# A change to a kernel

A Trainium2 kernel in Tile. Each change is traced through the code before it is run; then its result is given, and at the end why.

## The inputs

From the reference program:

~~~python
D_MODEL = 1024
BATCH = 1
SEQ = 512
DEPTH = 2
N_META = 16
MLA_HEADS = 8
Q_LORA = 384
KV_LORA = 256
QK_NOPE = 64
QK_ROPE = 32
V_HEAD = 64
ROPE_THETA = 10000.0
Q_BLOCK = 128
HG_HEADS = 4
HG_KDIM = 128
HG_VDIM = 128
HG_CHUNK = 64
D_FF = 2816
EPS = 1e-6
NEG_BIG = -1e30
F_MIN = 1e-20
MLA_WIDTH = MLA_HEADS * V_HEAD
HG_FWIDTH = HG_HEADS * HG_KDIM
HG_WIDTH = HG_HEADS * HG_VDIM
IN_SPLITS = (Q_LORA, KV_LORA, QK_ROPE, HG_FWIDTH, HG_FWIDTH, HG_WIDTH, HG_WIDTH, D_MODEL, D_MODEL)
D_IN = sum(IN_SPLITS)
DEPTH_2 = 1
SSM_WIDTH = D_MODEL // 2
SSM_GROUP = 16
SSM_GROUPS = SSM_WIDTH // SSM_GROUP
SSM_STATE = 64
N_HEADS = 8
HEAD_DIM = 64
ATTN_WIDTH = N_HEADS * HEAD_DIM
KV_DIM = HEAD_DIM
IDX_HEADS = 4
IDX_DIM = 64
INDEX_TOPK = 256
N_BRANCH = 2
D_FF_2 = -(-8 * D_MODEL // (3 * 256)) * 256
RMS_EPS = 1e-6
DT_MIN = 1e-3
DT_MAX = 1e-1
IN_SIZES = (SSM_WIDTH, ATTN_WIDTH, KV_DIM, KV_DIM, IDX_HEADS * IDX_DIM, IDX_DIM, IDX_HEADS, N_BRANCH * D_MODEL)
def setup_inputs(seed=0):
    out = dict(first_inputs(seed))
    for name, value in second_inputs(seed + 1).items():
        if name != "x":
            out[name + "_2"] = value
    return out
def setup_inputs(seed=0):
    import zlib
    import numpy as np
    out = dict(_drawn_inputs(seed))
    spreads = {}
    factors = {'ffn1_norm': 3.308,
     'mix_norm': 3.058,
     'q_norm': 8.0,
     'kv_norm': 8.0,
     'hg_lb_raw': 2.827,
     'hg_norm': 4.759,
     'ffn2_norm': 3.972,
     'norm1_g_2': 4.723,
     'A_re_2': 64.0,
     'A_im_2': 36.392,
     'log_dt_2': 36.976,
     'B_re_2': 51.296,
     'B_im_2': 51.168,
     'C_re_2': 51.352,
     'C_im_2': 51.816,
     'b_glu_2': 44.317,
     'q_norm_g_2': 8.0,
     'k_norm_g_2': 8.0,
     'idx_k_norm_g_2': 7.672,
     'norm2_g_2': 3.569}
    for name, (base, spread) in spreads.items():
        noise = np.random.default_rng([zlib.crc32(name.encode()), seed]).standard_normal(out[name].shape)
        drawn = base * np.exp(spread * noise) if base else spread * noise
        out[name] = __import__('jax').numpy.asarray(drawn.astype(out[name].dtype))
    for name, factor in factors.items():
        out[name] = (out[name] * factor).astype(out[name].dtype)
    return out
~~~

## The kernel

This version passes the check below. Parts that the changes do not touch are left out, as marked.

~~~python
import math
import numpy as np
import concourse.bass as bass
import concourse.tile as tile
from concourse import mybir
F32 = mybir.dt.float32
F32R = mybir.dt.float32r
U8 = mybir.dt.uint8
AF = mybir.ActivationFunctionType
OP = mybir.AluOpType
PSUM = bass.MemoryType.PSUM
D = 1024
KT = D // 128
SEQ = 512
META = 16
L = SEQ + META
DEPTH = 2
MLA_HEADS = 8
HG_HEADS = 4
D_FF = 2816
NJ = D_FF // 128
EPS = 1e-6
# ... lines 23 to 29 stand in the diff
TWO_PI = (6.28125, 0.0019350051879882812, 3.019916e-07)
PI_IN = 3.1415925
def _ktile(w):
    k, m = w.shape
    return w.reshape(k // 128, 128, m).transpose(1, 0, 2)
def chunk_table():
# ... lines 36 to 40 left out
    def ffn(tag, l, gate, up, down):
# ... lines 42 to 46 left out
        for t, (j0, j1) in enumerate(THIRDS):
# ... lines 48 to 50 left out
    for l in range(DEPTH):
# ... lines 52 to 55 left out
        swap = np.concatenate([rot[16:], rot[:16]])
        add(f"kpe{l}", KT, 128, cols("w_in", l, 640 + np.concatenate([rot, rot, rot, swap])))
        for m in range(3):
            add(f"cq{l}.{m}", KT, 128, cols("w_in", l, 128 * m + r))
        for j in range(HG_HEADS):
            for i, n in enumerate("qfig"):
# ... lines 62 to 99 left out
    def two(key0, i0, key1, i1):
        p0, p1 = cols(key0, 0, i0), cols(key1, 0, i1)
        return lambda a: np.concatenate([p0(a), p1(a)], axis=1)
# ... lines 103 to 113 left out
for _l in range(DEPTH):
    for _n, _k in (("ffn1_norm", 8), ("mix_norm", 8), ("q_norm", 3), ("kv_norm", 2), ("hg_norm", 1), ("ffn2_norm", 8)):
        GAINS[_n, _l] = (sum(k for _, k in GAINS.values()), _k)
for _n, _l, _k in (("final_norm", None, 8), ("norm1_g_2", 0, 8), ("norm2_g_2", 0, 8), ("b_glu_2", 0, 4),
                   ("q2", 0, 1), ("kk2", 0, 1)):
    GAINS[_n, _l] = (sum(k for _, k in GAINS.values()), _k)
NG = sum(k for _, k in GAINS.values())
def pack(a):
    out = {}
    xt = a["x"][0].T.reshape(KT, 128, SEQ).transpose(1, 0, 2)
    mt = a["meta_tokens"].T.reshape(KT, 128, META).transpose(1, 0, 2)
    out["x"] = np.concatenate([xt, mt], axis=2)
    w = np.zeros((len(CHUNKS), 128, 1024), np.float32)
# ... lines 127 to 129 left out
    pairs = {"q2": ("q_norm_g_2", "q_norm_g_2"), "kk2": ("idx_k_norm_g_2", "k_norm_g_2")}
    def gain(n, l):
        if n in pairs:
            return np.concatenate([a[k][l] for k in pairs[n]])
        return a[n] if l is None else a[n][l]
    out["gains"] = np.concatenate([gain(n, l).reshape(-1, 128).T for n, l in GAINS], axis=1)
# ... lines 136 to 138 left out
    ldt = np.repeat(a["log_dt_2"][0][:, None], 64, axis=1)
    out["s5a"] = np.stack([states(t)[:, :, 0] for t in (a["A_re_2"][0], a["A_im_2"][0], ldt)], axis=1)
    out["s5b"] = np.stack([states(t) for t in (a["B_re_2"][0], a["B_im_2"][0],
                                               a["C_re_2"][0].transpose(0, 2, 1), a["C_im_2"][0].transpose(0, 2, 1))], axis=1)
# ... lines 143 to 145 left out
    return {k: np.ascontiguousarray(v) for k, v in out.items()}
def constants():
    c = {}
    pos = np.concatenate([META + np.arange(SEQ), np.arange(META)]).astype(np.float32)
    inv = np.float32(10000.0) ** (-np.arange(16, dtype=np.float32) / np.float32(16))
    ang = pos[None, :] * inv[:, None]
    cos, sin = np.cos(ang).astype(np.float32), np.sin(ang).astype(np.float32)
# ... lines 153 to 162 stand in the diff
    c["reset"] = reset
    row = np.concatenate([np.arange(8)[::-1], 1 + np.arange(8), np.arange(8), np.arange(64), np.arange(64) > 0])
    c["steps"] = np.broadcast_to(row.astype(np.float32), (128, len(row)))
    half = np.arange(128) // 64
    c["halves"] = (half[:, None] == half[None, :]).astype(np.float32)
    return c
PLAIN = (AF.Copy, AF.Identity, AF.Square, AF.Relu, AF.Abs)
class Scalar:
    def __init__(self, tc):
        self.tc, self.e, self.last = tc, tc.nc.scalar, None
    def chain(self, i):
        i = i.ins
        if self.last is not None:
            self.tc.add_manual_dep(i, self.last.name, mybir.DependencyInfo(mybir.DependencyClass.NoSync, mybir.DependencyReason.DATA),
                                   reason="tables")
        self.last = i
    def activation(self, out, in_, func, **kw):
        i = self.e.activation(out, in_, func, **kw)
        if func not in PLAIN:
# ... lines 182 to 187 stand in the diff
        self.cost, self.fn, self.chunks = cost, fn, tuple(chunks)
def weave(*lists):
    totals = [max(sum(i.cost for i in x), 1e-9) for x in lists]
    at, done, out = [0] * len(lists), [0.0] * len(lists), []
    while True:
# ... lines 193 to 199 left out
        out.append(it)
class Kernel:
# ... lines 202 to 204 left out
    def __init__(self, ctx, tc, ins, out):
        self.tc, self.nc, self.ins, self.out = tc, tc.nc, ins, out
        self.sc = Scalar(tc)
        self.slots = ctx.enter_context(tc.tile_pool(name="slots", bufs=1))
        self.cst = ctx.enter_context(tc.tile_pool(name="cst", bufs=1))
        self.wp = ctx.enter_context(tc.tile_pool(name="wp", bufs=1))
        self.small = ctx.enter_context(tc.tile_pool(name="small", bufs=4))
        self.dram = ctx.enter_context(tc.tile_pool(name="dram", bufs=1, space=bass.MemoryType.DRAM))
        psum = ctx.enter_context(tc.tile_pool(name="psum", bufs=1, space=PSUM))
# ... lines 214 to 218 left out
    def bank(self):
        self.uid += 1
        self.banks += 1
        return self.psum.tile([128, 512], F32, tag="bank", bufs=8, name=f"bank_{self.uid}")
    def alloc(self, name, dt=F32, n=L):
        i = self.free_slots.pop(0)
        if self.N_SLOT - len(self.free_slots) > self.peak:
            self.peak, self.peak_at = self.N_SLOT - len(self.free_slots), name
        self.uid += 1
        t = self.slots.tile([128, n], dt, tag=f"s{i}", name=f"{name}_{self.uid}")
        self.slot_of = getattr(self, "slot_of", {})
        self.slot_of[id(t)] = (i, t)
        return t
    def free(self, *ts):
        for t in ts:
            i, _ = self.slot_of.pop(id(t))
            self.free_slots.append(i)
    def add(self, cost, fn, chunks=()):
        self.prog.append(Item(cost, fn, chunks))
    def run(self):
# ... lines 239 to 242 left out
        def dma(i):
            idx, nk, m, _ = CHUNKS[order[i]]
            t = self.wp.tile([128, 1024], F32, tag=f"raw{i % self.RAW}", name=f"raw_{i}")
            self.nc.sync.dma_start(t[:, :nk * m], self.ins["w"][idx, :, :nk * m])
            raws[i] = t
        def split(i):
# ... lines 249 to 253 left out
            self.sc.activation(hi[:, :n], t[:, :n], AF.Copy)
            e = self.nc.vector if i % 3 == 0 and order[i].split(".")[0] not in BUSY else self.nc.gpsimd
            e.tensor_tensor(lo[:, :n], t[:, :n], hi[:, :n].bitcast(F32), op=OP.subtract)
# ... lines 257 to 265 left out
                    n_dma += 1
        def load():
            nonlocal n_dma
            dma(n_dma)
# ... lines 270 to 275 stand in the diff
        for it in self.prog:
            if it.chunks:
                ahead(used + self.H)
                used += len(it.chunks)
            it.fn()
    def mm3(self, ps, w, x, k, wk, cols, start, stop, m=128):
# ... lines 282 to 284 left out
        for p, (c0, c1) in zip(ps, cols):
            mm(p, hi[:, wk, :m], xh[k][:, c0:c1], start=start, stop=False)
            mm(p, hi[:, wk, :m], xl[k][:, c0:c1], start=False, stop=False)
            mm(p, lo[:, wk, :m], xh[k][:, c0:c1], start=False, stop=stop)
    def accum(self, n):
        cols = [(0, 264), (264, 528)] if n == L else [(0, n)]
        return [self.bank()[:, :c1 - c0] for c0, c1 in cols], cols
    def fl(self, x):
        return x.bitcast(F32)
    def split_x(self, src, n, name, scale=None, lo="gpsimd"):
        nc = self.nc
        h, l = self.alloc(name + "h", F32R), self.alloc(name + "l", F32R)
        if scale is None:
            self.sc.activation(h[:, :n], src[:, :n], AF.Copy)
            getattr(nc, lo).tensor_tensor(l[:, :n], src[:, :n], self.fl(h[:, :n]), op=OP.subtract)
        else:
            self.sc.activation(h[:, :n], src[:, :n], AF.Copy, scale=scale)
            nc.vector.scalar_tensor_tensor(l[:, :n], src[:, :n], scale, self.fl(h[:, :n]), op0=OP.mult, op1=OP.subtract)
        return h, l
    def ln_exp(self):
        self.sc.preload_act_table_set("natural_log_exp_and_others")
# ... lines 306 to 312 stand in the diff
        v = self.alloc("var")
# ... lines 314 to 321 stand in the diff
        return r
    def rsqrt(self, r, v, n):
        nc = self.nc
        self.ln_exp()
        self.sc.activation(r[:, :n], v[:, :n], AF.Ln)
        self.sc.activation(r[:, :n], r[:, :n], AF.Exp, scale=-0.5)
# ... lines 328 to 331 left out
    def prep(self, m, n, gname, l, st):
        nc = self.nc
        h = self.h[m]
        xh, xl = self.split_x(h, n, "x", scale=self.gain(gname, l, m))
        st["xh"].append(xh)
        st["xl"].append(xl)
        sq = self.alloc("sq")
        self.sc.activation(sq[:, :n], h[:, :n], AF.Square)
        if m == 0:
            st["sum"] = sq
        else:
            nc.vector.tensor_tensor(st["sum"][:, :n], st["sum"][:, :n], sq[:, :n], op=OP.add)
            self.free(sq)
    def prep_end(self, n, st):
        if "R" in st:
# ... lines 347 to 353 stand in the diff
        g = {}
        def scaled(t, ps, cols):
            for p, (a, b) in zip(ps, cols):
                nc.vector.tensor_tensor(t[:, a:b], p, st["R"][:, a:b], op=OP.mult)
# ... lines 358 to 363 left out
        def evac_up(j, pu, cols, t, s):
# ... lines 365 to 368 left out
            self.sc.activation(gh[:, :n], t[:, :n], AF.Copy)
            nc.vector.tensor_tensor(gl[:, :n], t[:, :n], self.fl(gh[:, :n]), op=OP.subtract)
# ... lines 371 to 431 left out
    def dense(self, name, n, evac, st, nk=KT, k0=0, m=128, x=None, done=None, chunk=True):
        items = []
        segs = [(0, 264), (264, 528)] if n == L else [(0, n)]
        step = 2 if n == L else 1
        for i, (a, b) in enumerate(segs):
            at = {}
            for ka in range(0, nk, step):
                def fn(a=a, b=b, at=at, ks=range(ka, min(ka + step, nk)), last=i == len(segs) - 1):
                    if ks[0] == 0:
                        at["ps"] = self.bank()[:m, :b - a]
# ... lines 442 to 445 left out
                    if ks[-1] == nk - 1:
                        if not x:
                            self.prep_end(L, st)
# ... lines 449 to 451 left out
                items.append(Item(min(step, nk - ka) * 3 * 0.00042 * (b - a), fn, [name] if i == 0 and ka == 0 and chunk else []))
        return items
    def times_r(self, S, st, key, rows=128, steps=None):
        def evac(bk, a, b):
            if key not in S:
                S[key] = self.alloc(key.replace(".", "_"))
            if steps:
                self.nc.vector.tensor_tensor(S[key][:, :b].rearrange("p (j c) -> p c j", j=steps),
                                             bk.rearrange("p (c j) -> p c j", j=steps),
                                             st["R"][:, :b].rearrange("p (c j) -> p c j", j=steps), op=OP.mult)
            else:
                self.nc.vector.tensor_tensor(S[key][:rows, a:b], bk, st["R"][:rows, a:b], op=OP.mult)
        return evac
    def attention(self, units, geom, q, k, bias, sc, values, put):
        nc = self.nc
        U = {}
        def s_pass(u):
# ... lines 469 to 488 stand in the diff
            ri = self.small.tile([128, 1], F32, name="ri")
            nc.vector.reciprocal(ri[:n], sm[:n])
            U[u] = (p, ri)
        def t_pass(u):
            h, qt = units[u]
            c0, n, nb, meta = geom(qt)
            p, ri = U[u]
            ps = self.bank()
# ... lines 497 to 506 stand in the diff
                else:
                    self.sc.activation(d, s, AF.Copy)
            if nb:
                cp(pt[:, :128 * nb], ps[:, :128 * nb])
            if meta:
                cp(ptm[:, :n], pm)
            self.free(p)
            U[u] = (pt, ptm, ri)
        def o_pass(u):
            h, qt = units[u]
            c0, n, nb, meta = geom(qt)
            pt, ptm, ri = U.pop(u)
            bk = self.bank()[:n, :64]
            for b in range(nb):
                nc.tensor.matmul(bk, pt[:, 128 * b:128 * b + n], values(b, h), start=b == 0, stop=b == nb - 1 and not meta)
            if meta:
                nc.tensor.matmul(bk, ptm[:, :n], values(4, h), start=nb == 0, stop=True)
            nc.vector.tensor_scalar(put(h, qt)[:n, 64 * (h % 2):64 * (h % 2) + 64], bk, ri[:n], None, op0=OP.mult)
            if pt is not None:
                self.free(pt)
        n = len(units)
        items = []
        def width(u):
            _, _, nb, meta = geom(units[u][1])
            return 128 * nb + META * meta
        for t in range(n + 2):
            if t < n:
                items.append(Item(0.0017 * width(t) + 0.1, lambda t=t: s_pass(t)))
            if 0 <= t - 1 < n:
                items.append(Item(0.00085 * width(t - 1) + 0.1, lambda t=t: t_pass(t - 1)))
            if 0 <= t - 2:
                items.append(Item(0.00088 * width(t - 2) + 0.1, lambda t=t: o_pass(t - 2)))
        return items
    def meta_tile(self, name):
        return self.small.tile([META, 128], F32, name=name, bufs=2)
    def o_turn(self, o, om, n):
        nc = self.nc
        ot = self.alloc("ot")
        ps = self.bank()
        for qt in range(4):
            nc.tensor.transpose(ps[:, 128 * qt:128 * qt + 128], o[:, 128 * qt:128 * qt + 128], self.ident)
        self.sc.activation(ot[:, :SEQ], ps, AF.Copy)
        if n == L:
            pm = self.bank()
# ... lines 551 to 553 left out
    def gate_items(self, tag, n, S, st):
        items = []
# ... lines 556 to 560 left out
    def merge(self, tag, n, S, st, nxt):
# ... lines 562 to 606 left out
        def drop_x():
            self.free(st.pop("R"), *st.pop("xh"), *st.pop("xl"))
# ... lines 609 to 613 left out
    def split_y(self, S, key, src, n):
        S[key] = ([], [])
        for j in range(4):
            t = S.pop((src, j))
            hh, ll = self.split_x(t, n, key)
            S[key][0].append(hh)
            S[key][1].append(ll)
            self.free(t)
    def mixer(self, l, st, nxt):
        nc = self.nc
        nq = L if l == 0 else SEQ
        qts = ([4] if l == 0 else []) + [0, 1, 2, 3]
        S = {}
# ... lines 627 to 629 left out
            return self.times_r(S, st, key)
        def low_rank(name, count, gname, n, width):
            items = []
            for m in range(count):
# ... lines 634 to 645 stand in the diff
                    nc.vector.scalar_tensor_tensor(c[:, :n], c[:, :n], self.gain(gname, l, m), r[:, :n],
                                                   op0=OP.mult, op1=OP.mult)
                    hh, ll = self.split_x(c, n, name)
                    hs.append(hh)
                    ls.append(ll)
# ... lines 651 to 653 left out
            return items, Item(1.0, norm)
        def kpe_evac(bk, a, b):
            if "kr" not in S:
                S["kr"] = self.alloc("kr")
# ... lines 658 to 666 stand in the diff
            hs, ls = S["ckv"]
            hi, lo = self.split_of[f"v{l}"]
            vs = []
            for b in range(5):
                c0, nt = (128 * b, 128) if b < 4 else (SEQ, META)
                bk = self.bank()[:nt, :512]
                for k in range(2):
                    for i, (x, w) in enumerate(((hs, hi), (ls, hi), (hs, lo))):
                        nc.tensor.matmul(bk, x[k][:, c0:c0 + nt], w[:, k, :], start=k == 0 and i == 0, stop=k == 1 and i == 2)
                t = self.alloc(f"v{b}")
                self.sc.activation(t[:nt, :512], bk, AF.Copy)
                vs.append(t)
            S["v"] = vs
        def qk_items(j):
            items = []
            name = f"qk{l}.{j}"
            def q_evac(h):
                def evac(bk, a, b):
# ... lines 685 to 688 left out
                    nc.vector.tensor_tensor(q[0:96, a:b], bk[0:96], self.rope[0:96, a:b], op=OP.mult)
                    nc.vector.tensor_tensor(t[64:96, a:b], bk[96:128], self.rope[96:128, a:b], op=OP.mult)
                    nc.gpsimd.tensor_tensor(q[64:96, a:b], q[64:96, a:b], t[64:96, a:b], op=OP.add)
                return evac
            def k_evac(bk, a, b):
                for i in range(2):
                    h = 2 * j + i
# ... lines 696 to 702 stand in the diff
                             done=lambda h=h: self.free(S.pop(("qt", h))))
                items += part
            items += dense(name, L, k_evac, chunk=False, nk=2, k0=6, x=lambda: S["ckv"])
            return items
        def att_items(j):
# ... lines 708 to 714 stand in the diff
                if ("o", j) not in S:
                    S["o", j] = (self.alloc("o"), self.meta_tile("om") if l == 0 else None)
                o, om = S["o", j]
                return o[:, 128 * qt:128 * qt + 128] if qt < 4 else om
            def finish():
                o, om = S.pop(("o", j))
                S["ot", j] = self.o_turn(o, om, nq)
# ... lines 722 to 725 left out
            items = self.attention(units, geom, lambda h: S["q", h][0:96], lambda h: S["k", h][0:96], bias, 96 ** -0.5,
                                   values, put)
            return items + [Item(0.6, finish)]
        def hg_dense(j):
            items = []
            for n, w in (("f", L), ("i", L), ("q", nq), ("g", nq)):
                items += dense(f"h{n}{l}.{j}", w, times_r(f"z{n}.{j}"))
            return items
        XS = {j: {} for j in range(HG_HEADS)}
        def hg_start(j):
# ... lines 736 to 738 left out
            self.sc.activation(t[:, :L], zf[:, :L], AF.Sigmoid)
            k = self.alloc("k")
            self.sc.activation(k[:, :L], zf[:, :L], AF.Sigmoid, scale=-1.0)
            t2 = self.alloc("t2")
            self.sc.activation(t2[:, :nq], zq[:, :nq], AF.Sigmoid)
            t3 = self.alloc("t3")
            self.sc.activation(t3[:, :nq], zg[:, :nq], AF.Sigmoid)
            if l > 0:
                nc.vector.tensor_scalar(t[:, :L], t[:, :L], self.olb[:, j:j + 1], self.lb1[:, j:j + 1], op0=OP.mult, op1=OP.add)
                nc.vector.tensor_scalar(k[:, :L], k[:, :L], self.olb[:, j:j + 1], None, op0=OP.mult)
            nc.vector.tensor_scalar(t[:, :L], t[:, :L], F_MIN, None, op0=OP.max)
            self.sc.preload_act_table_set("natural_log")
            self.sc.activation(t[:, :L], t[:, :L], AF.Ln)
            nc.vector.tensor_tensor_scan(zf[:, :L], self.reset[:, :L], t[:, :L], 0.0, op0=OP.mult, op1=OP.add)
# ... lines 753 to 756 left out
        def hg_items(j):
            X = XS[j]
            def trans(src, key, real):
# ... lines 760 to 766 left out
                pm = self.bank() if real == 4 else ps[:, 384:512]
# ... lines 768 to 774 left out
            def state_in():
# ... lines 776 to 788 left out
                self.sc.activation(qh[:, :SEQ], b[:, :SEQ], AF.Exp)
                nc.gpsimd.tensor_tensor(qh[:, :SEQ], qh[:, :SEQ], X["q"][:, :SEQ], op=OP.mult)
                X.update(kh=e, eb=eb, qh=qh)
            def k_tok():
                trans(X["kh"], "kt", 3)
                self.free(X.pop("kh"))
            def states():
                kt, km = X.pop("kt")
                vt, vm = X["vt"]
                bk7 = self.bank()
                nc.tensor.matmul(bk7[:, 384:512], km, vm, start=True, stop=True)
                for c in range(3):
                    nc.tensor.matmul(bk7[:, 128 * c:128 * c + 128], kt[:, 128 * c:128 * c + 128],
                                     vt[:, 128 * c:128 * c + 128], start=True, stop=True)
                s = self.alloc("st", n=SEQ)
# ... lines 804 to 807 left out
                self.free(kt)
                X["s"] = s
                a = self.alloc("A", n=SEQ)
                nc.gpsimd.memset(a[:, :SEQ], 0.0)
                X["a"] = a
                if l == 0:
                    am = self.small.tile([META, META], F32, name="am")
                    nc.gpsimd.memset(am, 0.0)
                    X["am"] = am
            def el(i):
                h = LEVELS[i]
                n = L if l == 0 and h <= 8 else SEQ
                b, q, k = X["b"], X["q"], X["k"]
                d = self.alloc("X")
                def view(t):
                    return t[:, :n].rearrange("p (s two h) -> p s two h", two=2, h=h)
                bv, dv = view(b), view(d)
                nc.gpsimd.tensor_tensor(dv, bv, bv[:, :, 0:1, h - 1:h].to_broadcast([128, n // (2 * h), 2, h]), op=OP.subtract)
                self.sc.activation(dv[:, :, 1, :], dv[:, :, 1, :], AF.Exp)
# ... lines 827 to 833 stand in the diff
                h = LEVELS[i] if i < len(LEVELS) else 0
                two = max(1, 64 * (h > 0) // max(h, 1))
                nq2 = 64 if h else 128
                meta = l == 0 and h <= 8
                def second(t):
                    return t.rearrange("p (s two h) -> p s two h", two=2, h=h)[:, :, 1, :] if h else t
                for c in range(4):
                    sl = slice(128 * c, 128 * c + 128)
                    if h == 64:
                        nc.tensor.matmul(ps[:64, 64 * c:64 * c + 64], lhs[:, 128 * c:128 * c + 64],
                                         rhs[:, 128 * c + 64:128 * c + 128], start=True, stop=True)
                    else:
                        nc.tensor.matmul(ps[:, nq2 * c:nq2 * c + nq2], lhs[:, sl], second(rhs[:, sl]), start=True, stop=True)
                if h == 64:
                    nc.vector.tensor_copy(a[:64, :SEQ].rearrange("p (c t) -> p c t", c=4)[:, :, 64:],
                                          ps[:64, :256].rearrange("p (c t) -> p c t", c=4))
                elif h:
                    nc.vector.copy_predicated(a[:, :SEQ].rearrange("p (c s two h) -> p c s two h", c=4, two=2, h=h)[:, :, :, 1, :],
                                              second(self.lmask[:, i, :])[:, None].to_broadcast([128, 4, two, h]),
                                              ps[:, :256].rearrange("p (c s h) -> p c s h", c=4, h=h))
                else:
                    nc.vector.copy_predicated(a[:, :SEQ].rearrange("p (c t) -> p c t", c=4),
                                              self.lmask[:, i:i + 1, :].to_broadcast([128, 4, 128]),
                                              ps.rearrange("p (c t) -> p c t", c=4))
                if meta:
                    m = META // 2 if h else META
                    pm = (ps[:META, 256:256 + m] if h else self.bank()[:META, :m])
                    nc.tensor.matmul(pm, lhs[:, SEQ:L], second(rhs[:, SEQ:L]), start=True, stop=True)
                    if h:
# ... lines 863 to 875 stand in the diff
                bk7 = self.bank()
                for c in range(4):
                    sl = slice(128 * c, 128 * c + 128)
                    nc.tensor.matmul(bk7[:, sl], vt[:, sl], a[:, sl], start=True, stop=False)
                    nc.tensor.matmul(bk7[:, sl], s[:, sl], qh[:, sl], start=False, stop=True)
                o = self.alloc("ho")
                nc.vector.tensor_copy(o[:, :SEQ], bk7[:, :SEQ])
                if l == 0:
                    pm = self.bank()
                    nc.tensor.matmul(pm[:, :META], vm, X.pop("am"), start=True, stop=True)
                    nc.vector.tensor_copy(o[:, SEQ:L], pm[:, :META])
                self.free(a, s, qh, vt)
                sq = self.alloc("sq")
                self.sc.activation(sq[:, :nq], o[:, :nq], AF.Square)
                nc.gpsimd.tensor_tensor(o[:, :nq], o[:, :nq], X["g"][:, :nq], op=OP.mult)
                self.free(X.pop("g"))
# ... lines 892 to 898 stand in the diff
            items = [Item(0.8, v_tok), Item(1.5, lambda: (el(0), state_in())), Item(1.5, lambda: el(1)),
# ... lines 900 to 906 stand in the diff
        cq, cq_norm = low_rank("cq", 3, "q_norm", nq, 384)
        d0 = hg_dense(0)
        h1, h2 = len(d0) // 4, len(d0) // 2
        self.prog += ckv + dense(f"kpe{l}", L, kpe_evac, done=kpe_done) + [ckv_norm] + cq + d0[:h1] + [cq_norm] + d0[h1:h2]
        self.add(7.0, values, [f"v{l}"])
        self.prog += d0[h2:] + [Item(0.5, lambda: hg_start(0))] + qk_items(0)
        gates = self.gate_items(str(l), nq, S, st)
        for j in range(4):
            nextd = hg_dense(j + 1) + [Item(0.5, lambda j=j: hg_start(j + 1))] + qk_items(j + 1) if j < 3 else gates
            if j == 2:
                def drop():
# ... lines 918 to 920 left out
                    self.free(S.pop("kr"))
                nextd = nextd + [Item(0.0, drop)]
            if j == 3:
                cut = len(gates) - len(gates) // 4
                self.prog += weave(att_items(j) + [Item(0.0, lambda: self.free(*S.pop("v")))], hg_items(j), gates[:cut])
                self.prog += [Item(0.0, lambda: (self.split_y(S, "ya", "ot", nq), self.split_y(S, "yb", "y", nq)))] + gates[cut:]
            else:
                self.prog += weave(att_items(j), hg_items(j), nextd)
        self.merge(str(l), nq, S, st, nxt)
# ... lines 930 to 936 left out
    def sin_cos(self, t, s, c):
# ... lines 938 to 940 left out
        self.sc.activation(c, t, AF.Sin, scale=-1.0, bias=self.half_pi)
    def s5_setup_items(self):
# ... lines 943 to 947 left out
        X = {}
        mul, sub, add = OP.mult, OP.subtract, OP.add
# ... lines 950 to 968 left out
        def small():
# ... lines 970 to 1090 left out
        def within(qr):
# ... lines 1092 to 1103 left out
            for g in range(2):
                kv = ks[g][:16, :512].rearrange("q (i s p) -> q i s p", i=4, s=8)
                nc.vector.tensor_copy(ks[g][:16, :512], ps[g][:16, :512])
                w = self.small.tile([16, 4, 16], F32, name="dsk", bufs=2)
                tt(w, self.ident[:16, None, :16].to_broadcast([16, 4, 16]), dd[:, :, g:g + 1].to_broadcast([16, 4, 16]), mul)
# ... lines 1109 to 1115 left out
        fns = [params, small, coef, powers, magnitudes]
        for hf in range(2):
            fns += [lambda hf=hf: rotation(hf), lambda hf=hf: rotation_out(hf)]
        for qr in range(4):
# ... lines 1120 to 1122 left out
            fns.append(lambda qr=qr: within(qr))
        return [Item(0.5, f) for f in fns + [done]]
    def prep_2(self, m, st):
        nc = self.nc
        n = SEQ
        h = self.h[m]
        for i in range(2):
            sq = self.alloc("sq")
            self.sc.activation(sq[:, :n], h[:, :n], AF.Square)
            if m == 0:
                st["sum", i] = sq
            else:
                nc.vector.tensor_tensor(st["sum", i][:, :n], st["sum", i][:, :n], sq[:, :n], op=OP.add)
                self.free(sq)
            if i == 0:
                self.sc.activation(h[:, :n], h[:, :n], AF.Copy, scale=self.gain("final_norm", None, m))
        xh, xl = self.split_x(h, n, "x", scale=self.gain("norm1_g_2", 0, m))
        st["xh"].append(xh)
        st["xl"].append(xl)
# ... lines 1142 to 1148 stand in the diff
        nc.vector.tensor_tensor(v[:, :n], ps, rf[:, :n], op=OP.mult)
        nc.vector.tensor_tensor(v[:, :n], v[:, :n], rf[:, :n], op=OP.mult)
        nc.vector.tensor_scalar(v[:, :n], v[:, :n], 1.0 / D, EPS, op0=OP.mult, op1=OP.add)
        self.rsqrt(r, v, n)
        nc.vector.tensor_tensor(r[:, :n], r[:, :n], rf[:, :n], op=OP.mult)
        self.free(v)
        self.free(st.pop(("sum", 0)), st.pop(("sum", 1)))
        st["R"], st["rf"] = r, rf
    def block_2(self, st, nxt):
        nc = self.nc
        n = SEQ
        S = {}
        dr = self.s5
        mul, sub, add = OP.mult, OP.subtract, OP.add
        def residual():
            for h in self.h:
                nc.gpsimd.tensor_tensor(h[:, :n], h[:, :n], st["rf"][:, :n], op=mul)
            self.free(st.pop("rf"))
        def head_norm(key, gname):
# ... lines 1168 to 1174 stand in the diff
            head_norm("kk", "kk2")
            k2 = S["kk_"] = self.alloc("kk_")
            self.sc.activation(k2[0:64, :n], S["kk"][64:128, :n], AF.Copy)
            self.sc.activation(k2[64:128, :n], S["kk"][0:64, :n], AF.Copy)
        def vw_turn():
            e = S.pop("vw")
            ps = self.bank()
            for b in range(4):
                nc.tensor.transpose(ps[:, 68 * b:68 * b + 68], e[:68, 128 * b:128 * b + 128], self.ident[:68, :68])
            t = S["vt"] = self.alloc("vt")
            self.sc.activation(t[:, :272], ps[:, :272], AF.Copy)
# ... lines 1186 to 1188 left out
        def score(qt, h):
# ... lines 1190 to 1192 left out
            ps = self.bank()[:, :w]
            nc.tensor.matmul(ps, S[f"qi.{h // 2}"][row, 128 * qt:128 * qt + 128], ki[row, :w], start=True, stop=True)
            rel = self.alloc("rel")
            self.sc.activation(rel[:, :w], ps, AF.Relu)
# ... lines 1197 to 1203 stand in the diff
        def top(qt, first, last):
            acc = S["sc", qt][:, :128 * (qt + 1)]
            for i in range(first, last):
                m8 = self.small.tile([128, 8], F32, name="m8")
                nc.vector.max(m8, acc)
                nc.vector.match_replace(acc, m8, acc, TAKEN)
# ... lines 1210 to 1216 stand in the diff
                S["o", j] = self.alloc("o")
            return S["o", j][:, 128 * qt:128 * qt + 128]
        def att(qt):
# ... lines 1220 to 1233 left out
        def u_out(m):
# ... lines 1235 to 1238 left out
            src = dr["u"].rearrange("(g q) (j c) -> (q j) g c", q=16, j=8)
            nc.sync.dma_start(t[:, :n].rearrange("p (g c) -> p g c", g=8), src[:, 8 * m:8 * m + 8])
        def load(key, src, parts):
            t = S[key] = self.alloc("s5")
            v = t[:, :n].rearrange("p (i c) -> p i c", i=parts)
            nc.sync.dma_start(v, src)
# ... lines 1245 to 1355 left out
        for m in range(4):
            P += proj(f"u2.{m}", f"u.{m}", steps=8)
            P.append(item(lambda m=m: u_out(m)))
            if m == 1:
                P += proj("kk2", "kk") + [item(lambda: load_in(0))]
            if m == 2:
                P.append(item(kk_norm))
        P += proj("vw2", "vw", 68) + proj("qi2.0", "qi.0") + [item(vw_turn)] + proj("qi2.1", "qi.1") + [item(lambda: load_in(1))]
        q_items = []
        for m in range(4):
            q_items += proj(f"q2.{m}", f"q.{m}")
            if m:
                q_items.append(norm_item(m - 1))
        q_items.append(norm_item(3))
# ... lines 1370 to 1372 left out
        per = len(gates) // 16
# ... lines 1374 to 1382 left out
    def setup(self, more):
        nc = self.nc
        self.consts_now()
        def const(name, shape, dt=F32, src=None):
            t = self.cst.tile(shape, dt, name=name)
            nc.sync.dma_start(t, self.ins[src or name])
# ... lines 1389 to 1391 left out
        for k in range(KT):
            t = self.alloc(f"h{k}")
            nc.sync.dma_start(t, self.ins["x"][:, k, :])
            self.h.append(t)
# ... lines 1396 to 1401 stand in the diff
            t = self.cst.tile(shape, dt, name=name)
            nc.sync.dma_start(t, self.ins[name])
            return t
        self.mask = const("mask", [128, L])
        self.rope, self.reset = self.alloc("rope"), self.alloc("reset")
        nc.sync.dma_start(self.rope, self.ins["rope"])
        nc.sync.dma_start(self.reset, self.ins["reset"])
        self.ident = const("ident", [128, 128])
        self.halves = const("halves", [128, 128])
# ... lines 1411 to 1419 stand in the diff
        raw = self.lbr
        sm = self.cst.tile([128, 4, HG_HEADS], F32, name="lbw")
        mx, e0, e1 = sm[:, 0], sm[:, 1], sm[:, 2]
        nc.vector.tensor_tensor(mx, raw[:, 0], raw[:, 1], op=OP.max)
        nc.vector.tensor_tensor(e0, raw[:, 0], mx, op=OP.subtract)
        nc.vector.tensor_tensor(e1, raw[:, 1], mx, op=OP.subtract)
        self.sc.activation(sm[:, 1:3], sm[:, 1:3], AF.Exp)
        nc.vector.tensor_tensor(mx, e0, e1, op=OP.add)
        nc.vector.reciprocal(mx, mx)
        nc.vector.tensor_tensor(sm[:, 1:3], sm[:, 1:3], sm[:, 0:1].to_broadcast([128, 2, HG_HEADS]), op=OP.mult)
# ... lines 1430 to 1432 left out
        nc.vector.tensor_tensor(self.lb1, sm[:, 3], e0, op=OP.subtract)
        nc.vector.tensor_scalar(self.olb, self.lb1, -1.0, 1.0, op0=OP.mult, op1=OP.add)
    def consts_now(self):
        nc = self.nc
        self.ones = self.cst.tile([128, 128], F32, name="ones")
        nc.gpsimd.memset(self.ones, 1.0)
        self.eps = self.cst.tile([128, 1], F32, name="eps")
        nc.gpsimd.memset(self.eps, EPS)
    def build(self):
# ... lines 1442 to 1447 left out
        st, nxt = begin("ffn1_norm", 0, L)
# ... lines 1449 to 1452 left out
        late = Item(0.0, lambda: (self.setup_late(), self.lower_bounds()))
        for l in range(DEPTH):
            n2 = L if l == 0 else SEQ
            st_m, nxt_m = begin("mix_norm", l, L)
# ... lines 1457 to 1477 left out
def kernel(**inputs):
# ... lines 1479 to 1483 left out
    ins = {k: nc.dram_tensor(f"in_{k}_dram", v.shape, mybir.dt.from_np(v.dtype), kind="ExternalInput").ap()
# ... lines 1485 to 1493 left out
~~~

## The check

Each version is built for the chip and then run in the instruction-level simulator with its race detector on. The run must end, and the outputs must be finite and agree with the reference within bounds. A version can fail by a data race, a semaphore race, a deadlock, NaN or inf, wrong values, a read of memory that it has not written, or a refusal by the build. The simulator fills memory that was never written with NaN and refuses most reads of bytes that still belong to an earlier tile. Tile gives a tile its slot at its first write; tiles of one tag take their slots in the order in which the code first writes them, while other ready work may be reordered; a deadlock over slots is found when the kernel is built.

## Change 1, to the kernel above

~~~diff
--- before.py
+++ after.py
@@ -23,7 +23,7 @@
 NEG = -1e30
 F_MIN = 1e-20
 THIRDS = ((0, 8), (8, 15), (15, 22))
-LEVELS = (64, 32, 16, 8, 4, 2, 1)
+LEVELS = (64, 32, 16, 8, 4, 2)
 TOPK = 128
 TAKEN = -3e38
 ROUND = 12582912.0
@@ -153,10 +153,10 @@
     c["rope"] = np.concatenate([np.ones((64, L), np.float32), cos, cos, -sin, sin], axis=0)
     i = np.arange(128)
     tri = np.where(i[None, :] <= i[:, None], 0.0, NEG).astype(np.float32)
-    c["mask"] = np.concatenate([np.zeros((128, 384), np.float32), tri, np.zeros((128, META), np.float32)], axis=1)
+    c["mask"] = np.concatenate([np.zeros((128, META + 384), np.float32), tri], axis=1)
     c["ident"] = np.eye(128, dtype=np.float32)
     lm = [(i[:, None] // (2 * h) == i[None, :] // (2 * h)) & (i[:, None] % (2 * h) < h) & (i[None, :] % (2 * h) >= h)
-          for h in LEVELS] + [i[:, None] == i[None, :]]
+          for h in LEVELS] + [(i[:, None] // 2 == i[None, :] // 2) & (i[:, None] <= i[None, :])]
     c["lmask"] = np.stack(lm, axis=1).astype(np.float32)
     reset = np.ones((128, L), np.float32)
     reset[:, ::128] = 0.0
@@ -182,6 +182,9 @@
             self.chain(i)
     def preload_act_table_set(self, name):
         self.chain(self.e.preload_act_table_set(name))
+def meta_first(a, b):
+    out = [(a, min(b, SEQ), a + META)] if a < SEQ else []
+    return out + ([(max(a, SEQ), b, max(a, SEQ) - SEQ)] if b > SEQ else [])
 class Item:
     __slots__ = ("cost", "chunks", "fn")
     def __init__(self, cost, fn, chunks=()):
@@ -270,6 +273,7 @@
             n_dma += 1
         load()
         self.setup(load)
+        self.warm()
         while n_dma < self.RAW:
             load()
         ahead(1)
@@ -306,7 +310,7 @@
     def gain(self, name, l, k):
         o, _ = GAINS[name, l]
         return self.gains[:, o + k:o + k + 1]
-    def rms_factor(self, srcs, n, width, name, over=None):
+    def rms_factor(self, src, n, width, name, over=None):
         nc = self.nc
         over = self.ones if over is None else over
         r = self.alloc(name)
@@ -314,8 +318,7 @@
         segs = [(0, 264), (264, 528)] if n == L else [(0, n)]
         for c0, c1 in segs:
             p = self.bank()[:, :c1 - c0]
-            for j, s in enumerate(srcs):
-                nc.tensor.matmul(p, over, s[:, c0:c1], start=j == 0, stop=j == len(srcs) - 1)
+            nc.tensor.matmul(p, over, src[:, c0:c1], start=True, stop=True)
             self.sc.activation(v[:, c0:c1], p, AF.Identity, scale=1.0 / width, bias=self.eps)
         self.rsqrt(r, v, n)
         self.free(v)
@@ -347,7 +350,7 @@
             return
         if "sum" not in st:
             return self.prep_2_end(st)
-        st["R"] = self.rms_factor([st["sum"]], n, D, "R")
+        st["R"] = self.rms_factor(st["sum"], n, D, "R")
         self.free(st.pop("sum"))
     def ffn(self, tag, n, st, alpha, nxt):
         nc = self.nc
@@ -469,20 +472,18 @@
             h, qt = units[u]
             c0, n, nb, meta = geom(qt)
             qa, ka = q(h)[:, c0:c0 + n], k(h)
-            wr = 128 * nb
-            w = wr + META * meta
+            w = META * meta + 128 * nb
+            w0 = min(w, 512)
             ps = self.bank()
-            if nb:
-                nc.tensor.matmul(ps[:n, :wr], qa, ka[:, 0:wr], start=True, stop=True)
-            if meta:
-                pm = ps[:n, wr:w] if w <= 512 else self.bank()[:n, :META]
-                nc.tensor.matmul(pm, qa, ka[:, SEQ:L], start=True, stop=True)
+            nc.tensor.matmul(ps[:n, :w0], qa, ka[:, :w0], start=True, stop=True)
+            if w > w0:
+                pm = self.bank()[:n, :w - w0]
+                nc.tensor.matmul(pm, qa, ka[:, w0:w], start=True, stop=True)
             p = self.alloc("p")
             nm = self.small.tile([128, 1], F32, name="nm")
             sm = self.small.tile([128, 1], F32, name="sm")
-            w0 = min(w, 512)
             nc.vector.tensor_tensor_reduce(p[:n, :w0], ps[:n, :w0], bias(qt)[:, :w0], -sc, 3e38, OP.add, OP.min, nm[:n])
-            if w > 512:
+            if w > w0:
                 n0, nm = nm, self.small.tile([128, 1], F32, name="nm2")
                 nc.vector.tensor_tensor_reduce(p[:n, w0:w], pm, bias(qt)[:, w0:w], -sc, n0[:n], OP.add, OP.min, nm[:n])
             self.sc.activation(p[:n, :w], p[:n, :w], AF.Exp, scale=-1.0, bias=nm[:n], accum_out=sm[:n])
@@ -497,10 +498,11 @@
             pt = self.alloc("pt") if nb else None
             ptm = self.meta_tile("ptm") if meta else None
             for b in range(nb):
-                nc.tensor.transpose(ps[:, 128 * b:128 * b + n], p[:n, 128 * b:128 * b + 128], self.ident[:n, :n])
+                o = META * meta + 128 * b
+                nc.tensor.transpose(ps[:, 128 * b:128 * b + n], p[:n, o:o + 128], self.ident[:n, :n])
             if meta:
                 pm = ps[:META, 128 * nb:128 * nb + n] if nb < 4 else self.bank()[:META, :n]
-                nc.tensor.transpose(pm, p[:n, 128 * nb:128 * nb + META], self.ident[:n, :n])
+                nc.tensor.transpose(pm, p[:n, :META], self.ident[:n, :n])
             def cp(d, s):
                 if u % 2 == 0:
                     nc.vector.tensor_copy(d, s)
@@ -634,12 +636,16 @@
                 def done(m=m):
                     sq = self.alloc("sq")
                     self.sc.activation(sq[:, :n], S[f"{name}.{m}"][:, :n], AF.Square)
-                    S[f"{name}sq.{m}"] = sq
+                    if m == 0:
+                        S[f"{name}sq"] = sq
+                    else:
+                        nc.vector.tensor_tensor(S[f"{name}sq"][:, :n], S[f"{name}sq"][:, :n], sq[:, :n], op=OP.add)
+                        self.free(sq)
                 items += dense(f"{name}{l}.{m}", n, times_r(f"{name}.{m}"), done=done)
             def norm():
-                sqs = [S.pop(f"{name}sq.{m}") for m in range(count)]
-                r = self.rms_factor(sqs, n, width, "r" + name)
-                self.free(*sqs)
+                sq = S.pop(f"{name}sq")
+                r = self.rms_factor(sq, n, width, "r" + name)
+                self.free(sq)
                 hs, ls = [], []
                 for m in range(count):
                     c = S.pop(f"{name}.{m}")
@@ -658,9 +664,10 @@
                 S["kt"] = self.alloc("kt")
             kr, kt = S["kr"], S["kt"]
             nc.vector.tensor_tensor(kt[64:128, a:b], bk[64:128], st["R"][64:128, a:b], op=OP.mult)
-            nc.vector.tensor_tensor(kr[64:96, a:b], kt[64:96, a:b], self.rope[64:96, a:b], op=OP.mult)
-            nc.vector.tensor_tensor(kt[64:96, a:b], kt[96:128, a:b], self.rope[96:128, a:b], op=OP.mult)
-            nc.vector.tensor_tensor(kr[64:96, a:b], kr[64:96, a:b], kt[64:96, a:b], op=OP.add)
+            nc.vector.tensor_tensor(kt[64:96, a:b], kt[64:96, a:b], self.rope[64:96, a:b], op=OP.mult)
+            for c0, c1, d in meta_first(a, b):
+                nc.vector.tensor_tensor(kr[64:96, d:d + c1 - c0], kt[96:128, c0:c1], self.rope[96:128, c0:c1], op=OP.mult)
+                nc.vector.tensor_tensor(kr[64:96, d:d + c1 - c0], kr[64:96, d:d + c1 - c0], kt[64:96, c0:c1], op=OP.add)
         def kpe_done():
             self.free(S.pop("kt"))
         def values():
@@ -696,7 +703,8 @@
                     if ("k", h) not in S:
                         S["k", h] = self.alloc("k")
                         nc.gpsimd.tensor_copy(S["k", h][64:96, :], S["kr"][64:96, :])
-                    self.sc.activation(S["k", h][0:64, a:b], bk[64 * i:64 * i + 64], AF.Copy)
+                    for c0, c1, d in meta_first(a, b):
+                        self.sc.activation(S["k", h][0:64, d:d + c1 - c0], bk[64 * i:64 * i + 64, c0 - a:c1 - a], AF.Copy)
             for i in range(2):
                 h = 2 * j + i
                 part = dense(name, nq, q_evac(h), chunk=i == 0, nk=3, k0=3 * i, x=lambda: S["cq"],
@@ -708,7 +716,7 @@
             def geom(qt):
                 return (128 * qt, 128, qt + 1, True) if qt < 4 else (SEQ, META, 0, True)
             def bias(qt):
-                return self.mask[:, 384 - 128 * qt:L] if qt < 4 else self.mask[:META, 384:384 + META]
+                return self.mask[:, 384 - 128 * qt:L] if qt < 4 else self.mask[:META, META + 384:2 * META + 384]
             def values(b, h):
                 return S["v"][b][:128 if b < 4 else META, 64 * h:64 * h + 64]
             def put(h, qt):
@@ -827,7 +835,20 @@
                 self.sc.activation(dv[:, :, 0, :], dv[:, :, 0, :], AF.Exp, scale=-1.0)
                 nc.vector.tensor_tensor(dv[:, :, 1, :], dv[:, :, 1, :], view(q)[:, :, 1, :], op=OP.mult)
                 nc.vector.tensor_tensor(dv[:, :, 0, :], dv[:, :, 0, :], view(k)[:, :, 0, :], op=OP.mult)
-                X["x", i] = d
+                X["x", i] = d, d
+            def pairs():
+                n = L if l == 0 else SEQ
+                b, q, k = X.pop("b"), X.pop("q"), X.pop("k")
+                dk, dq = self.alloc("dk"), self.alloc("dq")
+                def two(t):
+                    return t[:, :n].rearrange("p (s f) -> p s f", f=2)
+                nc.gpsimd.tensor_tensor(two(dk), two(b)[:, :, 0:1].to_broadcast([128, n // 2, 2]), two(b), op=OP.subtract)
+                self.sc.activation(dq[:, :n], dk[:, :n], AF.Exp, scale=-1.0)
+                self.sc.activation(dk[:, :n], dk[:, :n], AF.Exp)
+                nc.vector.tensor_tensor(dq[:, :n], dq[:, :n], q[:, :n], op=OP.mult)
+                nc.gpsimd.tensor_tensor(dk[:, :n], dk[:, :n], k[:, :n], op=OP.mult)
+                self.free(b, q, k)
+                X["x", len(LEVELS)] = dk, dq
             def take(i, lhs, rhs):
                 ps = self.bank()
                 a = X["a"]
@@ -863,13 +884,9 @@
                         pm = pm.rearrange("p (s h) -> p s h", h=h)
                     nc.vector.copy_predicated(second(X["am"][:, :]), second(self.lmask[:META, i, :META]), pm)
             def pe(i):
-                if i < len(LEVELS):
-                    d = X.pop(("x", i))
-                    take(i, d, d)
-                    self.free(d)
-                else:
-                    take(i, X["k"], X["q"])
-                    self.free(X.pop("k"), X.pop("q"), X.pop("b"))
+                dk, dq = X.pop(("x", i))
+                take(i, dk, dq)
+                self.free(*((dk,) if dk is dq else (dk, dq)))
             def out():
                 a, s, qh = X.pop("a"), X.pop("s"), X.pop("qh")
                 vt, vm = X.pop("vt")
@@ -892,7 +909,7 @@
                 X.update(o=o, sq=sq)
             def norm():
                 sq, o = X.pop("sq"), X.pop("o")
-                r = self.rms_factor([sq], nq, 128, "ro")
+                r = self.rms_factor(sq, nq, 128, "ro")
                 nc.vector.scalar_tensor_tensor(o[:, :nq], o[:, :nq], self.gain("hg_norm", l, 0), r[:, :nq], op0=OP.mult, op1=OP.mult)
                 self.free(sq, r)
                 S["y", j] = o
@@ -900,7 +917,7 @@
                      Item(0.7, k_tok), Item(1.0, states)]
             n = len(LEVELS)
             for i in range(n + 1):
-                items.append(Item(1.0, lambda i=i: (el(i + 2) if i + 2 < n else None, pe(i))))
+                items.append(Item(1.0, lambda i=i: (el(i + 2) if i + 2 < n else pairs() if i + 2 == n else None, pe(i))))
             items += [Item(2.0, out), Item(1.0, norm)]
             return items
         ckv, ckv_norm = low_rank("ckv", 2, "kv_norm", L, 256)
@@ -1142,7 +1159,7 @@
     def prep_2_end(self, st):
         nc = self.nc
         n = SEQ
-        rf = self.rms_factor([st["sum", 0]], n, D, "rf")
+        rf = self.rms_factor(st["sum", 0], n, D, "rf")
         ps = self.accum(n)[0][0]
         nc.tensor.matmul(ps, self.ones, st["sum", 1][:, :n], start=True, stop=True)
         r, v = self.alloc("R"), self.alloc("var")
@@ -1168,7 +1185,7 @@
             e = S[key]
             sq = self.alloc("sq")
             self.sc.activation(sq[:, :n], e[:, :n], AF.Square)
-            r = self.rms_factor([sq], n, 64, "r", self.halves)
+            r = self.rms_factor(sq, n, 64, "r", self.halves)
             nc.vector.scalar_tensor_tensor(e[:, :n], e[:, :n], self.gain(gname, 0, 0), r[:, :n], op0=mul, op1=mul)
             self.free(sq, r)
         def kk_norm():
@@ -1197,7 +1214,7 @@
             if h == 0:
                 S["sc", qt] = self.alloc("sc")
             acc = S["sc", qt]
-            prev = self.mask[:, 384 - 128 * qt:512] if h == 0 else acc[:, :w]
+            prev = self.mask[:, META + 384 - 128 * qt:L] if h == 0 else acc[:, :w]
             wi = S["vt"][:, 68 * qt + 64 + h:68 * qt + 65 + h]
             nc.vector.scalar_tensor_tensor(acc[:, :w], rel[:, :w], wi, prev, op0=mul, op1=add)
             self.free(rel)
@@ -1210,7 +1227,7 @@
             if last == TOPK // 8:
                 nc.vector.tensor_scalar(acc, acc, TAKEN, NEG, op0=OP.not_equal, op1=mul)
         def bias(qt):
-            return S["sc", qt][:, :128 * (qt + 1)] if qt else self.mask[:, 384:512]
+            return S["sc", qt][:, :128 * (qt + 1)] if qt else self.mask[:, META + 384:L]
         def put(h, qt):
             j = h // 2
             if ("o", j) not in S:
@@ -1396,6 +1413,10 @@
             if k in (2, 5):
                 more()
         self.lbr = const("lb", [128, DEPTH, HG_HEADS])
+    def warm(self):
+        ps = self.bank()
+        for i in range(13):
+            self.nc.tensor.matmul(ps[:, :128], self.ones, self.ones, start=True, stop=True)
     def setup_late(self):
         nc = self.nc
         def const(name, shape, dt=F32):
@@ -1411,9 +1432,10 @@
         self.lmask = self.cst.tile([128, len(LEVELS) + 1, 128], U8, name="lmask")
         for i in range(2):
             t = self.alloc("lm")
-            v = t[:, :512].rearrange("p (i c) -> p i c", i=4)
-            nc.sync.dma_start(v, self.ins["lmask"][:, 4 * i:4 * i + 4])
-            nc.vector.tensor_copy(self.lmask[:, 4 * i:4 * i + 4], v)
+            k = 4 - i
+            v = t[:, :128 * k].rearrange("p (i c) -> p i c", i=k)
+            nc.sync.dma_start(v, self.ins["lmask"][:, 4 * i:4 * i + k])
+            nc.vector.tensor_copy(self.lmask[:, 4 * i:4 * i + k], v)
             self.free(t)
     def lower_bounds(self):
         nc = self.nc
~~~

### Trace

1. The hunks, in diff order.
 - `LEVELS` loses 1: six entries, and `lmask` goes from 8 to 7 planes.
 - `mask` becomes 400 zero columns, then `tri`. The last `lm` plane becomes the pair triangle.
 - New `meta_first(a, b)`. `self.warm()` is called after `self.setup(load)`.
 - `rms_factor` takes one tile and issues one matmul per segment. Callers: `prep_end`, `low_rank`, `prep_2_end`, `head_norm`, hg `norm`.
 - `s_pass` and `t_pass` put the meta keys at columns 0:16 of scores and `p`.
 - `low_rank` sums the squares into one slot.
 - `kpe_evac` and `k_evac` write meta-first columns of `kr` and `k`.
 - The MLA `bias`, and `prev` and `bias` in block 2, index the new mask.
 - New `pairs()`; `X["x", i]` is a couple; `pe` and the item loop change.
 - `warm` uses one bank and 13 matmuls. `setup_late` loads 4 + 3 planes.

2. Mask shape and indices. Width is 16+384+128 = 528 = L, which matches `const("mask", [128, L])`. MLA qt=0 gives 384:528, 144 columns: 16 zeros, then `tri`. `w = META * meta + 128 * nb` = 144. For qt=2, 128:528 is 400 = w. For qt=3, 0:528 is 528 = w, with 400 zeros (16 meta, 384 earlier keys) before `tri`. For qt=4, rows 0:16 and columns 400:416 are the 16×16 corner of `tri`; w = 16. All agree.

3. Block 2 uses of the mask. `self.mask[:, META + 384 - 128 * qt:L]`: qt=0 is 400:528, exactly `tri`; qt=3 is 16:528, 512 wide, ending in `tri`. `bias` for qt=0 is 400:528. No printed reader keeps the old columns.

4. `meta_first`. (0,264) gives `(0, 264, 16)`: destination 16:280. (264,528) gives `(264, 512, 280)` and `(512, 528, 0)`: destinations 280:528 and 0:16. The union is 0:528 with no overlap. The copy `S["k", h][64:96, :]` from `kr` reads all 528 columns. Is column 0:16 of `kr` written by then? It is written by the second kpe segment, and `dense(f"kpe{l}", ...)` stands before `qk_items(0)` in `self.prog`.

5. `kpe_evac` arithmetic. Previously `kr` = a·cos, `kt[64:96]` = swap·sin, then the sum. Now `kt[64:96]` is multiplied by cos in place, `kr` at the shifted place takes `kt[96:128]` × `rope[96:128]`, and `kt[64:96, c0:c1]` is added. Rows 96:128 of `kt` are not overwritten. The inputs of each instruction start on the same partition (64/64, 96/96, 64/64), so the Trainium skill's VectorE warning about two SBUF inputs in different quadrants does not apply. Output on 64:96 from input on 96:128 is 32 lanes at a quadrant start.

6. `k_evac`. `bk[64 * i:64 * i + 64, c0 - a:c1 - a]`: for a=264 the slices are 0:248 and 248:264, against a bank slice 264 wide. Destination widths are 248 and 16. Closed. Both halves of `k`, rope and no-rope, share one column order.

7. `s_pass`. qt=0: w0=144, one matmul. qt=3: w=528, w0=512, a 512-column matmul filling one bank, plus `pm` of 16 columns from `ka[:, 512:528]`, the last 16 real keys. `pm` is defined and read under the same test `w > w0`. qt=4: `ka[:, :16]`, the meta keys, against `qa` at 512:528, since `q` kept its order. In block 2 the printed `width` formula gives at most 512 if meta is false; its geometry lines are left out.

8. `t_pass`. `o = META * meta + 128 * b`; qt=3, b=3: 400:528, the end of a 528-wide `p`, all exponentiated by `p[:n, :w]`. Meta is `p[:n, :META]`. Values index b=0..3 for real tokens and 4 for meta, and `pt` still holds real block b at 128b. The pairing holds.

9. `rms_factor`. Every printed caller passes a tile. `start=True, stop=True` on each segment's own bank. Low rank: m=0 stores `sq`, m=1,2 add and free; `done` closures run in program order, m=0 first. `S.pop(f"{name}sq")` finds the key for "cq" and "ckv". The sum across partitions and chunks is unchanged up to rounding.

10. The mathematics of `pairs`. In pair (t0, t1): `dk` = b0 − b, then `dq` = exp(−dk) = exp(b−b0), then `dk` = exp(b0−b). `dq` is computed before the in-place Exp on `dk`. For s≤t in a pair the product is exp(b_t − b_s): (0,0) 1, (0,1) f1, (1,1) 1. The mask `(i//2 == j//2) & (i <= j)` has s on rows and t on columns, the same as `lhs` = k and `rhs` = q. The old level 1 and the diagonal are both covered.

11. Can the positive exponent overflow? b1−b0 is ln f with f clamped by `F_MIN` = 1e-20, so the exponent is at most about 46 and exp about 1e20. With k ≤ 1 and 128 channels the unmasked sums stay far below 3e38, for finite q of ordinary size. Masked entries such as (1,0) are large but finite, and `copy_predicated` drops them. For (1,1), 1e20·1e-20 gives 1 with relative error only, as both come from the same stored difference. The small side, q·1e-20, is above fp32 subnormals for ordinary q. Closed.

12. Item order. n=6. i=0..3 call `el(2)`..`el(5)`; i=4 calls `pairs()` then `pe(4)`; i=5 calls `pe(5)`; i=6 calls `pe(6)`, popping `("x", 6)` set at i=4. `pairs` pops b, q, k after the last `el` and after `state_in`. `out` reads a, s, qh, vt, g, not these. `pe` frees one tile when `dk is dq`, two otherwise: no double free.

13. `take(6, ...)`. h=0: nq2=128, `lmask[:, 6:7, :]` exists among 7 planes. Meta in layer 0: `lhs[:, SEQ:L]` was written because `n = L if l == 0`; mask `[:16, 6, :16]` has aligned pairs because 512 is even, and `reset[:, ::128]` restarts b at 512. In layer 1, n=512 and meta is false, so the unwritten tail of `q` is not read.

14. Operands of `pairs`. GpSimd reads only SBUF; the broadcast view is [128, n/2, 2]. ScalarE Exp goes through the table chain. No PSUM on GpSimd.

15. `lmask` loading. k=4: planes 0:4, 512 columns; k=3: planes 4:7, 384 columns, `rearrange` with i=3. Matches the tile of `len(LEVELS) + 1` = 7.

16. `warm`. `self.ones` is written by GpSimd `memset` in `consts_now`, inside `setup`, before `warm`. 13 fp32 matmuls write `ps[:, :128]`, each with start=True, same engine; the Trainium skill says matmuls complete in program order, so the overwrites are ordered. Nobody reads the bank, so nothing stale reaches a result, and its next holder starts after release.

17. Slots. At i=4 the old code held x4, x5, x6, b, q, k: six. The new one holds x4, x5, b, q, k, dk, dq: seven before the free. Does `free_slots.pop(0)` run dry? `N_SLOT` and part of `weave` are in left-out lines, so the total cannot be formed. After i=4 the new code holds three fewer than that moment (b, q, k), and `low_rank` holds fewer squares. Earlier, `states` holds `kt` and the new `st` beside x0, x1, b, q, k, qh, vt, g, a count near the i=4 one. No failure is shown, but this stays open.

18. Weighing. No printed line gives a wrong index, an unwritten read or an illegal operand. The riskiest new access is the full-width read of `kr` and `k` after the meta-first scatter, closed by `meta_first` covering 0:528. The residual risk is one extra slot at `dk, dq = self.alloc("dk"), self.alloc("dq")`, which would be a failure while building. The forecast is a pass.

Verdict before the run: it passes the check (chance of passing: 85 in 100).

### Result

The version passed the check.

## Why change 1 passed

A near version was refused by the build:

~~~text
ValueError: Not enough space for pool "small" with 6.5625 kb per partition, max_allocated=0 in MemoryType.SB. There was 6.3125 kb per partition left
  Pool allocated at kernel.py:214
  line 1511, in kernel: with tile.TileContext(nc) as tc, ExitStack() as ctx:
~~~

From that version to this one (the hunks that bear on the fault; 4 others are left out):

~~~diff
--- before.py
+++ after.py
@@ -24,5 +24,5 @@
 F_MIN = 1e-20
 THIRDS = ((0, 8), (8, 15), (15, 22))
-LEVELS = (64, 32, 16, 8, 4)
+LEVELS = (64, 32, 16, 8, 4, 2)
 TOPK = 128
 TAKEN = -3e38
@@ -837,14 +837,11 @@
                 nc.vector.tensor_tensor(dv[:, :, 0, :], dv[:, :, 0, :], view(k)[:, :, 0, :], op=OP.mult)
                 X["x", i] = d, d
-            def quads():
+            def pairs():
                 n = L if l == 0 else SEQ
                 b, q, k = X.pop("b"), X.pop("q"), X.pop("k")
-                mid = self.small.tile([128, L // 4], F32, name="mid", bufs=2)
                 dk, dq = self.alloc("dk"), self.alloc("dq")
-                def four(t):
-                    return t[:, :n].rearrange("p (s f) -> p s f", f=4)
-                nc.gpsimd.tensor_tensor(mid[:, :n // 4, None], four(b)[:, :, 1:2], four(b)[:, :, 2:3], op=OP.add)
-                nc.vector.scalar_tensor_tensor(four(dk), mid[:, :n // 4, None].to_broadcast([128, n // 4, 4]), 0.5, four(b),
-                                               op0=OP.mult, op1=OP.subtract)
+                def two(t):
+                    return t[:, :n].rearrange("p (s f) -> p s f", f=2)
+                nc.gpsimd.tensor_tensor(two(dk), two(b)[:, :, 0:1].to_broadcast([128, n // 2, 2]), two(b), op=OP.subtract)
                 self.sc.activation(dq[:, :n], dk[:, :n], AF.Exp, scale=-1.0)
                 self.sc.activation(dk[:, :n], dk[:, :n], AF.Exp)
~~~

The easiest place to break was the replaced last level. The rule comes from the builder's message: every pool must fit in the bytes left per partition.

The near version asked 6.5625 kb (6720 bytes) for `small` with 6.3125 kb (6464 bytes) left, so it was 256 bytes over. Its extra tile there is `mid = self.small.tile([128, L // 4], F32, name="mid", bufs=2)`: 132 × 4 = 528 bytes, twice, 1056 before padding. Without it the request falls to at most 5664 bytes.

This version needs no midpoint. `two(b)[:, :, 0:1].to_broadcast([128, n // 2, 2])` reads the reference straight from `b`, and `dk`, `dq` come from numbered slots. Its seventh `lmask` plane costs 128 bytes more in `cst`, leaving about 6336, which is still enough.

The values hold too. `pairs()` forms exp(b_t − b_s) from one stored difference. The mask `(i[:, None] // 2 == i[None, :] // 2) & (i[:, None] <= i[None, :])` covers the old level 1 and the diagonal. The clamp `F_MIN` bounds the exponent within a pair near 46, so the discarded products stay finite.

On a chip. No chip run of this version is shown, and a pass in the simulator leaves that open.

The trace in hindsight. Steps 10 to 13 decided the values, and steps 4 to 8 the key order.

Step 17 is wrong at "After i=4 the new code holds three fewer than that moment (b, q, k)". `pe(4)` also frees x4, so seven falls to three, four fewer. Its "a count near the i=4 one" is loose. The tiles it names for `states` are ten, while i=4 holds twelve once qh, vt, g, s and a are added.

The slot total rested on left-out lines. The pass settles that doubt: the extra slot was available. The trace made no check of the `small` pool, where the near version failed. Step 7 leaned on unprinted geometry for block 2.

To carry over. When a kernel's SBUF pools are nearly full, as the message shows here, count the padded bytes times `bufs` of each new named tile against what is left. Also count live slots at the item where a merged level allocates its two operands.
